# A change to a kernel

A Trainium2 kernel in raw Bass. Each change is traced through the code before it is run; then its result is given, and at the end why.

## The inputs

From the reference program:

~~~python
D_MODEL = 1024
BATCH = 1
SEQ = 256
DEPTH = 1
CHUNK = 64
D_MIX = D_MODEL
D_GMLP = D_MIX // 2
GMLP_GROUPS = 4
GMLP_GROUP_W = D_GMLP // GMLP_GROUPS
SGU_BLOCK = 128
D_DIFF = D_MIX - D_GMLP
DIFF_HEADS = 4
DIFF_QK_DIM = D_DIFF // DIFF_HEADS // 2
DIFF_V_DIM = 2 * DIFF_QK_DIM
Q_BLOCK = 128
REL_BUCKETS = 32
REL_MAX_DIST = 128
N_EXPERTS = 32
TOP_K = 4
D_EXPERT = D_MODEL
SWIGLU_ALPHA = 1.702
SWIGLU_LIMIT = 7.0
MOE_BLOCK = 256
NORM_EPS = 1e-5
NEG_INF = -1e30
D_IN = 2 * D_GMLP + 2 * D_DIFF + DIFF_HEADS * DIFF_V_DIM
kernel_name = 'hybrid_gmlp_diffattn_moe'
F32 = jnp.float32
_drawn_inputs = setup_inputs
def setup_inputs(seed: int = 0) -> dict:
    key = jax.random.key(seed)
    ks = jax.random.split(key, 24)
    nrm = lambda k, shape: jax.random.normal(k, shape, F32)
    L = DEPTH
    return {
        'x': nrm(ks[0], (BATCH, SEQ, D_MODEL)),
        'rel_bias_table': 0.5 * nrm(ks[1], (REL_BUCKETS, DIFF_HEADS)),
        'mix_norm_g': 1.0 + 0.02 * nrm(ks[2], (L, D_MODEL)),
        'w_in': nrm(ks[3], (L, D_MODEL, D_IN)) * D_MODEL ** -0.5,
        'sgu_ln_g': 1.0 + 0.02 * nrm(ks[4], (L, D_GMLP)),
        'sgu_ln_b': 0.02 * nrm(ks[5], (L, D_GMLP)),
        'sgu_w': nrm(ks[6], (L, GMLP_GROUPS, SGU_BLOCK, SGU_BLOCK)) * SGU_BLOCK ** -0.5,
        'sgu_b': 1.0 + 0.1 * nrm(ks[7], (L, GMLP_GROUPS, SGU_BLOCK)),
        'gmlp_out_g': 1.0 + 0.02 * nrm(ks[8], (L, D_GMLP)),
        'lambda_q1': 0.1 * nrm(ks[9], (L, DIFF_QK_DIM)),
        'lambda_k1': 0.1 * nrm(ks[10], (L, DIFF_QK_DIM)),
        'lambda_q2': 0.1 * nrm(ks[11], (L, DIFF_QK_DIM)),
        'lambda_k2': 0.1 * nrm(ks[12], (L, DIFF_QK_DIM)),
        'diff_subln_g': 1.0 + 0.02 * nrm(ks[13], (L, DIFF_V_DIM)),
        'w_out': nrm(ks[14], (L, D_MIX, D_MODEL)) * D_MIX ** -0.5,
        'ffn_norm_g': 1.0 + 0.02 * nrm(ks[15], (L, D_MODEL)),
        'router_w': nrm(ks[16], (L, D_MODEL, N_EXPERTS)) * D_MODEL ** -0.5,
        'router_b': 0.01 * nrm(ks[17], (L, N_EXPERTS)),
        'w_mlp1': nrm(ks[18], (L, N_EXPERTS, D_MODEL, 2 * D_EXPERT)) * D_MODEL ** -0.5,
        'b_mlp1': 0.01 * nrm(ks[19], (L, N_EXPERTS, 2 * D_EXPERT)),
        'w_mlp2': nrm(ks[20], (L, N_EXPERTS, D_EXPERT, D_MODEL)) * D_EXPERT ** -0.5,
        'b_mlp2': 0.01 * nrm(ks[21], (L, N_EXPERTS, D_MODEL)),
        'final_norm_g': 1.0 + 0.02 * nrm(ks[22], (D_MODEL,)),
    }
def setup_inputs(seed=0):
    import zlib
    import numpy as np
    out = dict(_drawn_inputs(seed))
    spreads = {}
    factors = {'sgu_ln_g': 9.859,
     'sgu_ln_b': 24.857,
     'lambda_q1': 3.291,
     'lambda_k1': 7.332,
     'diff_subln_g': 12.237,
     'router_b': 10.609,
     'b_mlp1': 29.171,
     'b_mlp2': 21.78,
     'final_norm_g': 22.656,
     'gmlp_out_g': 10.293,
     'lambda_k2': 8.654,
     'sgu_b': 3.602,
     'ffn_norm_g': 3.864}
    for name, (base, spread) in spreads.items():
        noise = np.random.default_rng([zlib.crc32(name.encode()), seed]).standard_normal(out[name].shape)
        drawn = base * np.exp(spread * noise) if base else spread * noise
        out[name] = __import__('jax').numpy.asarray(drawn.astype(out[name].dtype))
    for name, factor in factors.items():
        out[name] = (out[name] * factor).astype(out[name].dtype)
    return out
~~~

## The kernel

This version passes the check below. Parts that the changes do not touch are left out, as marked.

~~~python
import math
import numpy as np
import concourse.bass as bass
from concourse import mybir
from contextlib import ExitStack
TOKENS, D = 256, 1024
P = 128
TT = TOKENS // P
KC = D // P
GM = 512
GROUPS = 4
HEADS, QK = 4, 64
BUCKETS, MAX_DIST = 32, 128
EXPERTS, TOP_K = 32, 4
SLOTS = 64
MAX_EXTRA = (TOKENS * TOP_K - 1) // SLOTS
EPS = 1e-5
LIMIT, ALPHA = 7.0, 1.702
LAM_INIT = 0.8 - 0.6 * math.exp(0.0)
MASKED = -1e30
WARM = (40, 8, 8, 8, 18)
REL = 384
def bucket_onehot():
    rel = np.arange(REL) - (TOKENS - 1)
    side = BUCKETS // 2
    exact = side // 2
    n = np.abs(rel)
    nf = np.maximum(n, 1).astype(np.float32)
    far = exact + (np.log(nf / np.float32(exact)) / np.float32(math.log(MAX_DIST / exact))
                   * np.float32(side - exact)).astype(np.int32)
    bucket = np.where(rel > 0, side, 0) + np.where(n < exact, n, np.minimum(far, side - 1))
    return (np.arange(BUCKETS)[:, None] == bucket[None, :]).astype(np.float32)
def hybrid_block_kernel(nc, a, out):
    f32, bf16, i32, u32 = mybir.dt.float32, mybir.dt.bfloat16, mybir.dt.int32, mybir.dt.uint32
    ALU = mybir.AluOpType
    ACT = mybir.ActivationFunctionType
    AX = mybir.AxisListType.X
    ds = bass.ds
    rel_scratch = nc.dram_tensor("rel_scratch", (HEADS, REL), f32, kind="Internal").ap()
    x_d = a["x"].rearrange("b (t p) d -> p (b t) d", p=P)
    out_d = out.rearrange("b (t p) d -> p (b t) d", p=P)
    w_in_d = a["w_in"].rearrange("l (k p) n -> p (l k) n", p=P)
    w_out_d = a["w_out"].rearrange("l (k p) n -> p (l k) n", p=P)
    router_w_d = a["router_w"].rearrange("l (k p) n -> p (l k) n", p=P)
    w1_d = a["w_mlp1"].rearrange("l e (k p) n -> (l e) p k n", p=P)
    w2_d = a["w_mlp2"].rearrange("l e (k p) n -> (l e) p k n", p=P)
    ctx = ExitStack()
    with ctx:
        def sb(name, shape, dt=f32):
            return ctx.enter_context(nc.sbuf_tensor(name, shape, dt))
        def sem(name):
            return ctx.enter_context(nc.semaphore(name))
# ... lines 53 to 55 left out
        N_WIN = 3
        WIN = KC * 512
        win_space = sb("win_space", [P, N_WIN * WIN])
        first_w2 = [None, None]
        first_w2[0] = win_space[:, 2 * WIN:3 * WIN].rearrange("p (k n) -> p k n", n=D)
        def win_slot(s):
            at = (0, 2, 1)[s] * WIN
            return win_space[:, at:at + WIN].rearrange("p (k n) -> p k n", k=KC)
        taken = [0]
        def early(width, parts=P):
            taken[0] += width
            assert taken[0] <= KC * D
            return w2_ring[0:parts, taken[0] - width:taken[0]]
# ... lines 69 to 71 left out
        LW = P + TOKENS
        probs = early(2 * HEADS * LW).rearrange("p (h m k) -> p h m k", h=HEADS, m=2)
        used = [0]
        def late(width, parts=P):
            used[0] += width
            assert used[0] <= 2 * WIN
            return win_space[0:parts, used[0] - width:used[0]]
# ... lines 79 to 82 left out
        b2_sb = late(D, EXPERTS)
        final_g = late(D)
        top_hot = late(TT * TOP_K * EXPERTS).rearrange("p (t k e) -> p t k e", t=TT, k=TOP_K)
        top_gated = late(TT * TOP_K * EXPERTS).rearrange("p (t k e) -> p t k e", t=TT, k=TOP_K)
# ... lines 87 to 96 left out
        IW = 256
# ... lines 98 to 118 left out
        VR = 25
# ... lines 120 to 128 left out
        before = sb("before", [P, P])
# ... lines 130 to 148 left out
        def cols(n):
            columns[0] += n
            return columns[0] - n
        S_X, S_MAX, S_NEG, S_SUM, S_BN, S_MV, S_LN = cols(2), cols(16), cols(16), cols(16), cols(12), cols(4), cols(2)
        S_HEAD, S_GATE, S_X2, S_TOP, S_GSUM, S_X3 = cols(8), cols(2), cols(4), cols(2), cols(2), cols(4)
        def st(c, n=1):
            return stats[:, c:c + n]
        ps = ctx.enter_context(nc.psum_tensor("ps", [P, 8, 512], f32))
# ... lines 157 to 159 left out
        def moe_ps(t, half):
            return ps[:, 4 + 2 * t + half, :]
# ... lines 162 to 164 left out
        router_in, b1_in, late_in = sem("router_in"), sem("b1_in"), sem("late_in")
        rel_stored, rel_loaded, stored = sem("rel_stored"), sem("rel_loaded"), sem("stored")
        U1, U2 = 8, 4
        UNITS = U1 + U2
# ... lines 169 to 197 left out
        act_turned, act_t_ready, y_ready = sem("act_turned"), sem("act_t_ready"), sem("y_ready")
        moe_done, x3_ready, y_out = sem("moe_done"), sem("x3_ready"), sem("y_out")
        y_out_late = sem("y_out_late")
        last_squares, last_mean, last_root = sem("last_squares"), sem("last_mean"), sem("last_root")
        last_scale, x3_scaled = sem("last_scale"), sem("x3_scaled")
        block = ctx.enter_context(nc.Block())
        def load_first_w2(eng, v):
            return eng.dma_start(first_w2[v], w2_d[0, :, v * KC // 2:(v + 1) * KC // 2, :])
        def load_unit(eng, e, u):
            if u < U1:
                n = KC // U1
                dst, src = w1[:, u * n:(u + 1) * n, :], w1_d
            else:
                n, v = KC // U2, u - U1
                dst, src = w2[:, v * n:(v + 1) * n, :], w2_d
                u = v
            if not isinstance(e, int):
                view = src[ds(e, 1), :, u * n:(u + 1) * n, :].rearrange("e p k n -> (e p) k n")
            else:
                view = src[e, :, u * n:(u + 1) * n, :]
            return eng.dma_start(dst, view)
        W_IN_ORDER = [3, 2, 4, 1, 0]
        @block.sync
        def _(sp):
            for t in range(TT):
                sp.dma_start(x[:, t, :], x_d[:, t, :]).then_inc(x_in[t], 16)
            lambdas = list(enumerate(("lambda_q1", "lambda_k1", "lambda_q2", "lambda_k2")))
            for n, name in lambdas[:2]:
                sp.dma_start(lam_rows[:, n, :], a[name]).then_inc(lam_in, 16)
# ... lines 227 to 253 left out
            sp.wait_ge(sgu_turned, 1)
            for u in range(U1, UNITS):
                load_unit(sp, 1, u).then_inc(unit_in[u], 16)
            sp.wait_ge(zu_done, TT)
            load_first_w2(sp, 0).then_inc(first_w2_in[0], 16)
            sp.wait_ge(mixed_done, 4)
            sp.dma_start(b2_sb, a["b_mlp2"][0]).then_inc(late_in, 16)
            sp.dma_start(final_g, bass.AP(a["final_norm_g"].tensor, 0, [[0, P], [1, D]])).then_inc(late_in, 16)
            for u in range(U1):
                sp.wait_ge(units_used, u + 1)
                load_unit(sp, 1, u).then_inc(unit_in[u], 16)
            with sp.Fori(2, EXPERTS) as e:
                for u in range(UNITS):
                    sp.wait_ge(units_used, e * UNITS + (u + 1 - UNITS))
                    load_unit(sp, e, u).then_inc(unit_in[u], 16)
            sp.wait_ge(jobs_ready, 1)
            more = sp.value_load(n_extra[0:1, 0:1], min_val=0, max_val=MAX_EXTRA)
            with sp.If(more > 0):
                with sp.Fori(0, MAX_EXTRA) as j:
                    e = sp.value_load(job_i[0:1, 0, ds(j, 1)], min_val=0, max_val=EXPERTS - 1)
                    for u in range(UNITS):
                        sp.wait_ge(units_used, j * UNITS + (EXPERTS - 1) * UNITS + u + 1)
                        load_unit(sp, e, u).then_inc(unit_in[u], 16)
            for t in range(TT):
                for half, ready in enumerate((y_out, y_out_late)):
                    c = slice(half * 512, (half + 1) * 512)
                    sp.wait_ge(ready, t + 1)
                    sp.dma_start(out_d[:, t, c], h[:, t, c]).then_inc(stored, 16)
            sp.wait_ge(stored, 16 * 2 * TT)
        @block.gpsimd
        def _(pool):
            g = nc.gpsimd
            made = [0]
            def step(ins):
                made[0] += 1
                ins.then_inc(pool_step, 1)
            def settle():
                pool.wait_ge(pool_step, made[0])
            pool.dma_start(vec_rows[16:20, :], a["gmlp_out_g"].rearrange("l (k p) -> (l k) p", p=P)).then_inc(vec_more_in, 16)
            pool.dma_start(vec_rows[20:21, :], a["diff_subln_g"]).then_inc(vec_more_in, 16)
            pool.dma_start(rel_table, a["rel_bias_table"]).then_inc(rel_in, 16)
            step(g.memset(ident[:, :], 0.0))
            step(g.memset(flip[:, :], 0.0))
            settle()
            g.affine_select(out=ident[:, :], in_=ident[:, :], compare_op=ALU.not_equal, fill=1.0,
                            base=0, pattern=[[-1, P]], channel_multiplier=1).then_inc(consts, 1)
            pool.dma_start(onehot_sb, a["bucket_onehot"]).then_inc(rel_in, 16)
            g.affine_select(out=flip[:, :], in_=flip[:, :], compare_op=ALU.not_equal, fill=1.0,
                            base=1 - P, pattern=[[1, P]], channel_multiplier=1).then_inc(consts, 1)
            step(g.memset(before[:, :], 1.0))
            step(g.memset(pick[:, :], 0.0))
            step(g.memset(routes[:, EXPERTS, :], 0.0))
            step(g.iota(slot_no[:, :, :], pattern=[[0, 2], [1, SLOTS]], base=1, channel_multiplier=0,
                        allow_small_or_imprecise_dtypes=True))
            step(g.iota(expert_no[:, :], pattern=[[1, EXPERTS]], base=0, channel_multiplier=0,
                        allow_small_or_imprecise_dtypes=True))
            step(g.iota(job_no[:, :], pattern=[[1, MAX_EXTRA]], base=0, channel_multiplier=0,
                        allow_small_or_imprecise_dtypes=True))
            settle()
            step(g.affine_select(out=before[:, :], in_=before[:, :], compare_op=ALU.is_gt, fill=0.0,
                                 base=0, pattern=[[1, P]], channel_multiplier=-1))
            for part in range(3):
                settle()
                step(g.affine_select(out=pick[:, :], in_=pick[:, :], compare_op=ALU.not_equal, fill=1.0,
                                     base=-part * EXPERTS, pattern=[[-1, EXPERTS]], channel_multiplier=1))
            pool.wait_ge(b1_in, 48)
            step(g.tensor_copy(b1_parts[:, :], b1_raw))
            settle()
            step(g.tensor_tensor(b1_rest[EXPERTS:2 * EXPERTS, :], b1_raw[EXPERTS:2 * EXPERTS, :],
                                 b1_parts[EXPERTS:2 * EXPERTS, :], ALU.subtract))
            step(g.tensor_tensor(b1_rest[2 * EXPERTS:, :], b1_raw[2 * EXPERTS:, :],
                                 b1_parts[2 * EXPERTS:, :], ALU.subtract))
            settle()
            step(g.tensor_copy(b1_parts[EXPERTS:2 * EXPERTS, :], b1_rest[EXPERTS:2 * EXPERTS, :]))
            step(g.tensor_copy(b1_parts[2 * EXPERTS:, :], b1_rest[2 * EXPERTS:, :]))
            settle()
            step(g.tensor_tensor(b1_raw[2 * EXPERTS:, :], b1_rest[2 * EXPERTS:, :],
                                 b1_parts[2 * EXPERTS:, :], ALU.subtract))
            settle()
            g.tensor_copy(b1_parts[2 * EXPERTS:, :], b1_raw[2 * EXPERTS:, :]).then_inc(b1_split, 1)
            pool.wait_ge(b1_split, 1)
            for t in range(TT):
                pool.wait_ge(h2_turned, 2 * t + 2)
                pool.wait_ge(h_split, 2 * t + 1)
                g.tensor_tensor(h[:, t, :], h[:, t, :], h_parts[:, 0, t, :], ALU.subtract).then_inc(h_rest, 1)
                pool.wait_ge(h_split, 2 * t + 2)
                g.tensor_tensor(h_parts[:, 2, t, :], h[:, t, :], h_parts[:, 1, t, :], ALU.subtract).then_inc(h_low, 1)
        @block.scalar
        def _(act):
            s = nc.scalar
            made = [0]
            def link(ins):
                made[0] += 1
                ins.then_inc(act_step, 1)
                act.wait_ge(act_step, made[0])
            act.dma_start(vec_rows[0:8, :], a["mix_norm_g"].rearrange("l (k p) -> (l k) p", p=P)).then_inc(vec_in, 16)
            act.dma_start(vec_rows[8:16, :], a["ffn_norm_g"].rearrange("l (k p) -> (l k) p", p=P)).then_inc(vec_in, 16)
            act.dma_start(vec_rows[21:25, :], a["sgu_b"][0]).then_inc(vec_in, 16)
            act.wait_ge(eps_ready, 1)
            link(s.activation(st(S_X), eps[:, :], ACT.Sqrt))
            for t in range(TT):
                act.wait_ge(x_in[t], 16)
                link(s.activation(junk[:, :], x[:, t, :], ACT.Square, accum_out=st(S_X + t)))
                s.activation(st(S_X + t), st(S_X + t), ACT.Sqrt, bias=eps[:, :], scale=1.0 / D).then_inc(root, 1)
            act.wait_ge(rel_made, 1)
            s.activation(rel_row, ps[0:HEADS, 5, 0:REL], ACT.Copy).then_inc(rel_row_ready, 1)
            act.wait_ge(rel_row_ready, 1)
            act.dma_start(rel_scratch, rel_row).then_inc(rel_stored, 16)
            act.wait_ge(rel_stored, 16)
            act.dma_start(rel_rev, bass.AP(rel_scratch.tensor, 0, [[1, P], [REL, HEADS], [1, TOKENS]])).then_inc(rel_loaded, 16)
            act.wait_ge(x_turned, 4)
            act.dma_start(ln_g, bass.AP(a["sgu_ln_g"].tensor, 0, [[0, P], [1, GM]])).then_inc(ln_in, 16)
# ... lines 366 to 368 left out
            for n in range(4):
                act.wait_ge(kq_done, n + 1)
                dst = (k_t if n < 2 else q_t)[:, 2 * (n % 2):2 * (n % 2) + 2, :]
                s.activation(dst.rearrange("p h k -> p (h k)"), ps[:, n, :], ACT.Copy,
                             scale=1.0 if n < 2 else QK ** -0.5).then_inc(kq_ready, 1)
            for t in range(TT):
                act.wait_ge(v_done, t + 1)
                s.activation(v_sb[:, t, :], ps[:, 4 + t, :], ACT.Copy).then_inc(v_ready, 1)
            def exps(hd):
                for t in range(TT):
                    for m in range(2):
                        n = 4 * hd + 2 * t + m
                        act.wait_ge(biased, n + 1)
                        lo, hi = (0, P) if t == 0 else (P, LW)
                        row = probs[:, hd, m, lo:hi]
                        s.activation(row, row, ACT.Exp, bias=st(S_NEG + n),
                                     accum_out=st(S_SUM + n)).then_inc(exps_done, 1)
# ... lines 386 to 401 left out
            act.wait_ge(act_step, made[0])
            s.activation(st(S_HEAD, 8), st(S_HEAD, 8), ACT.Sqrt, bias=eps[:, :], scale=1.0 / P).then_inc(root, 1)
            for t in range(TT):
                act.wait_ge(zu_done, t + 1)
                s.activation(gate_u[:, t, :], ps[:, t, :], ACT.Gelu).then_inc(z_active, 1)
            for t in range(TT):
                act.wait_ge(sgu_out, t + 1)
                link(s.activation(junk[:, 0:GM], gate_u[:, t, :], ACT.Square, accum_out=st(S_GATE + t)))
            s.activation(st(S_GATE, 2), st(S_GATE, 2), ACT.Sqrt, bias=eps[:, :], scale=1.0 / GM).then_inc(root, 1)
            def half_squares(t, half):
                act.wait_ge(x2_ready, 2 * t + half + 1)
                return s.activation(junk[:, half * 512:(half + 1) * 512], x[:, t, half * 512:(half + 1) * 512], ACT.Square,
                                    accum_out=st(S_X2 + 2 * t + half)).then_inc(half_square, 1)
            def second_root(t):
                act.wait_ge(half_square, 2 * t + 2)
                act.wait_ge(half_mean, t + 1)
                s.activation(st(S_X2 + 2 * t + 1), st(S_X2 + 2 * t + 1), ACT.Sqrt, bias=st(S_X2 + 2 * t),
                             scale=1.0 / D).then_inc(root, 1)
            def high(t):
                act.wait_ge(mixed_done, 3)
                act.wait_ge(h2_ready, 2 * t + 2)
                s.activation(h_parts[:, 0, t, :], h[:, t, :], ACT.Copy).then_inc(h_split, 1)
            def middle(t):
                act.wait_ge(h_rest, t + 1)
                s.activation(h_parts[:, 1, t, :], h[:, t, :], ACT.Copy).then_inc(h_split, 1)
            half_squares(0, 0)
            half_squares(0, 1)
# ... lines 429 to 440 left out
            def expert_pass(n):
                act.wait_ge(glu_ready, n + 1)
                s.activation(sig, glu, ACT.Sigmoid, scale=ALPHA).then_inc(sig_ready, 1)
                act.wait_ge(scatter_turned, n + 1)
                s.activation(scatter.rearrange("p t s -> p (t s)"), up_ps[:, 1, 0:TT * P], ACT.Copy).then_inc(scatter_ready, 1)
                act.wait_ge(act_turned, n + 1)
                s.activation(act_t.rearrange("p c s -> p (c s)"), up_ps[:, 0, :], ACT.Copy).then_inc(act_t_ready, 1)
                act.wait_ge(units_used, n * UNITS + UNITS)
                s.activation(y_sb, y_ps, ACT.Copy).then_inc(y_ready, 1)
            with act.Fori(0, EXPERTS) as e:
                expert_pass(e)
            act.wait_ge(jobs_ready, 1)
            more = act.value_load(n_extra[0:1, 0:1], min_val=0, max_val=MAX_EXTRA)
            with act.If(more > 0):
                with act.Fori(EXPERTS, EXPERTS + MAX_EXTRA) as n:
                    expert_pass(n)
            link(s.activation(st(S_X), eps[:, :], ACT.Sqrt))
            for t in range(TT):
                for half in range(2):
                    act.wait_ge(x3_ready, 2 * t + half + 1)
                    c = slice(half * 512, (half + 1) * 512)
                    s.activation(junk[:, c], x[:, t, c], ACT.Square, accum_out=st(S_X3 + 2 * t + half)).then_inc(last_squares, 1)
                act.wait_ge(last_squares, 2 * t + 2)
                act.wait_ge(last_mean, t + 1)
                r = st(S_X3 + 2 * t + 1)
                s.activation(r, r, ACT.Sqrt, bias=st(S_X3 + 2 * t), scale=1.0 / D).then_inc(last_root, 1)
                act.wait_ge(last_scale, t + 1)
                act.wait_ge(x3_scaled, 2 * t + 2)
                s.activation(h[:, t, 512:D], h[:, t, 512:D], ACT.Copy, scale=r).then_inc(y_out_late, 1)
        @block.vector
        def _(dve):
            v = nc.vector
            made = [0]
            def link(ins):
                made[0] += 1
                ins.then_inc(dve_step, 1)
                dve.wait_ge(dve_step, made[0])
            def turned_out(bank, k0, t, scale):
                return v.tensor_tensor(feat_t[:, k0:k0 + 4, t * P:(t + 1) * P],
                                       ps[:, bank, :].rearrange("p (k s) -> p k s", k=4),
                                       scale.unsqueeze(2).broadcast_to([P, 4, P]), ALU.mult)
            v.memset(eps[:, :], EPS).then_inc(eps_ready, 1)
            v.memset(ones[:, :], 1.0).then_inc(eps_ready, 1)
            for t in range(TT):
                dve.wait_ge(root, t + 1)
                link(v.reciprocal(st(S_X + t), st(S_X + t)))
                v.tensor_scalar(h[:, t, :], x[:, t, :], st(S_X + t), None, ALU.mult).then_inc(x_normed, 1)
            dve.wait_ge(vec_turned, 1)
            link(v.tensor_copy(vec_cols[:, :], ps[:, 4, 0:VR]))
            v.tensor_scalar(subln_g, subln_g, 1.0 - LAM_INIT, None, ALU.mult).then_inc(vec_ready, 1)
            dve.wait_ge(vec_ready, 1)
            for n in range(4):
                dve.wait_ge(x_turned, n + 1)
                turned_out(n, 4 * (n % 2), n // 2, mix_g[:, 4 * (n % 2):4 * (n % 2) + 4]).then_inc(feat_ready, 1)
            dve.wait_ge(lam_in, 64)
            for n in range(2):
                v.tensor_tensor_reduce(out=lam_work[:, 0:QK], in0=lam_rows[:, 2 * n, :], in1=lam_rows[:, 2 * n + 1, :],
                                       scale=1.0, scalar=0.0, op0=ALU.mult, op1=ALU.add,
                                       accum_out=lam_work[:, QK + n:QK + n + 1]).then_inc(lam_sums, 1)
                dve.wait_ge(lam_sums, n + 1)
# ... lines 501 to 504 left out
            link(v.tensor_tensor(lam_work[:, QK + 4:QK + 5], lam_work[:, QK + 3:QK + 4], lam_work[:, QK + 2:QK + 3], ALU.subtract))
            v.tensor_scalar(lam_work[:, QK + 5:QK + 6], lam_work[:, QK + 4:QK + 5], -LAM_INIT, None, ALU.add).then_inc(lam_one, 1)
            for n in range(2):
                dve.wait_ge(rel_flipped, n + 1)
# ... lines 509 to 514 left out
            def bias_head(hd):
                for t in range(TT):
                    for m in range(2):
# ... lines 518 to 522 left out
                        link(v.tensor_tensor_reduce(
                            out=probs[:, hd, m, lo:hi], in0=ps[:, bank, lo:hi],
                            in1=rel_bias[:, hd, (P if t == 0 else 0):TOKENS], scale=1.0, scalar=-3e38,
                            op0=ALU.add, op1=ALU.max, accum_out=st(S_MAX + n)))
                        v.tensor_scalar(st(S_NEG + n), st(S_MAX + n), -1.0, None, ALU.mult).then_inc(biased, 1)
            def mix_head(hd):
                dve.wait_ge(exps_done, 4 * hd + 4)
                r = st(S_SUM + 4 * hd, 4)
                link(v.reciprocal(r, r))
                for t in range(TT):
                    c = S_SUM + 4 * hd + 2 * t
                    link(v.tensor_scalar(st(c + 1), st(c + 1), neg_lam[:, :], None, ALU.mult))
                    lo, hi = (0, P) if t == 0 else (P, LW)
                    p1, p2 = probs[:, hd, 0, lo:hi], probs[:, hd, 1, lo:hi]
                    link(v.tensor_scalar(p1, p1, st(c), None, ALU.mult))
                    v.scalar_tensor_tensor(out=p1, in0=p2, scalar=st(c + 1), in1=p1,
                                           op0=ALU.mult, op1=ALU.add).then_inc(attn_ready, 1)
            def turn_head(hd):
                dve.wait_ge(attn_turned, hd + 1)
                v.tensor_copy(attn_t[:, hd % 2, :], ps[:, hd, 0:LW]).then_inc(attn_t_ready, 1)
# ... lines 543 to 556 left out
            for t in range(TT):
                gv = gate_v[:, t, :]
                link(v.tensor_scalar(gv, gv, st(S_MV + 2 * t), st(S_LN + t), ALU.subtract, ALU.mult))
                link(v.tensor_tensor(gv, gv, ln_g, ALU.mult))
                v.tensor_tensor(gv, gv, ln_b, ALU.add).then_inc(ln_done, 1)
            dve.wait_ge(root, 4)
            link(v.reciprocal(st(S_HEAD, 8), st(S_HEAD, 8)))
            for t in range(TT):
                v.tensor_tensor(heads_out[:, t, :].rearrange("p (h d) -> p h d", h=HEADS),
                                ps[:, 4 + t, :].rearrange("p (h d) -> p h d", h=HEADS),
                                st(S_HEAD + 4 * t, 4).unsqueeze(2).broadcast_to([P, HEADS, P]),
                                ALU.mult).then_inc(mix_normed, 1)
            for t in range(TT):
                dve.wait_ge(mix_turned, t + 1)
# ... lines 571 to 581 left out
            for t in range(TT):
                v.tensor_scalar(gate_u[:, t, :], gate_u[:, t, :], st(S_GATE + t), None, ALU.mult).then_inc(mix_normed, 1)
            for t in range(TT):
                dve.wait_ge(mix_turned, 3 + t)
                turned_out(t, 0, t, gmlp_g).then_inc(feat_ready, 1)
            def residual(n):
                dve.wait_ge(mixed_done, n + 1)
                t, half = n // 2, n % 2
                c = slice(half * 512, (half + 1) * 512)
                v.tensor_tensor(x[:, t, c], ps[:, 4 + n, :], x[:, t, c], ALU.add).then_inc(x2_ready, 1)
            def half_root(t):
                dve.wait_ge(half_square, 2 * t + 1)
                c = st(S_X2 + 2 * t)
                v.tensor_scalar(c, c, 1.0 / D, EPS, ALU.mult, ALU.add).then_inc(half_mean, 1)
            def second_norm(t):
                dve.wait_ge(root, 6 + t)
                r = st(S_X2 + 2 * t + 1)
                link(v.reciprocal(r, r))
                for half in range(2):
                    c = slice(half * 512, (half + 1) * 512)
                    v.tensor_scalar(h[:, t, c], x[:, t, c], r, None, ALU.mult).then_inc(h2_ready, 1)
            def features(n):
                dve.wait_ge(h2_turned, n + 1)
                turned_out(n, 4 * (n % 2), n // 2, ffn_g[:, 4 * (n % 2):4 * (n % 2) + 4]).then_inc(h2_feat, 1)
            def choose(t):
                dve.wait_ge(router_done, t + 1)
                link(v.tensor_tensor(logits[:, t, :], ps[:, 4 + t, 0:EXPERTS], router_b[:, :], ALU.add))
                link(v.max(top_v[:, t, :], logits[:, t, :]))
                link(v.max_index(top_i[:, t, :], top_v[:, t, :], logits[:, t, :]))
                link(v.tensor_copy(top_f[:, t, :], top_i[:, t, :]))
                link(v.tensor_tensor(top_hot[:, t], expert_no[:, :].unsqueeze(1).broadcast_to([P, TOP_K, EXPERTS]),
                                     top_f[:, t, 0:TOP_K].unsqueeze(2).broadcast_to([P, TOP_K, EXPERTS]), ALU.is_equal))
                v.tensor_reduce(out=chosen[:, t, :], in_=top_hot[:, t].rearrange("p k e -> p e k"), op=ALU.add,
                                axis=AX).then_inc(chosen_ready, 1)
                v.tensor_scalar(st(S_TOP + t), top_v[:, t, 0:1], -1.0, None, ALU.mult).then_inc(top_ready, 1)
            for n in range(2):
                residual(n)
# ... lines 619 to 635 left out
            for t in range(TT):
                ins = v.scalar_tensor_tensor(out=routes[:, 0:EXPERTS, t], in0=ps[:, 6, t * EXPERTS:(t + 1) * EXPERTS],
                                             scalar=1.0, in1=chosen[:, t, :], op0=ALU.add, op1=ALU.mult)
            link(ins)
            def one_hots(route):
                for t in range(TT):
                    ins = v.tensor_scalar(hot[:, t, :], slot_no[:, 0, :], route[:, t:t + 1], None, ALU.is_equal)
                ins.then_inc(hot_ready, 1)
            def gated_hots(n, half=0):
                if not (isinstance(n, int) and n == 0):
                    dve.wait_ge(scatter_turned, n)
                for t in range(TT):
                    ins = v.tensor_scalar(hot_gated[:, t, :], slot_no[:, :, :].rearrange("p j s -> p (j s)"),
                                          route_now[:, half, t:t + 1], route_now[:, half, 2 + t:3 + t], ALU.is_equal, ALU.mult)
                ins.then_inc(gated_ready, 1)
            def gathered_out(n):
                dve.wait_ge(gather_done, n + 1)
                v.tensor_tensor(gathered_t, gather_ps, ffn_g.unsqueeze(2).broadcast_to([P, KC, SLOTS]), ALU.mult).then_inc(gathered_ready, 1)
            def swiglu(n, between=None):
                dve.wait_ge(units_used, n * UNITS + U1)
                if between:
                    between()
                v.tensor_scalar(glu, up_ps[:, :, 0::2], LIMIT, None, ALU.min).then_inc(glu_ready, 1)
                v.tensor_scalar(lin, up_ps[:, :, 1::2], LIMIT, -LIMIT, ALU.min, ALU.max).then_inc(lin_ready, 1)
                dve.wait_ge(sig_ready, n + 1)
                v.tensor_tensor(sig, sig, glu, ALU.mult).then_inc(prod_ready, 1)
                dve.wait_ge(prod_ready, n + 1)
                v.scalar_tensor_tensor(out=act_in, in0=lin, scalar=1.0, in1=sig, op0=ALU.add, op1=ALU.mult).then_inc(act_ready, 1)
            one_hots(routes[:, 0, :])
            dve.wait_ge(top_exps, 2)
            link(v.reciprocal(st(S_GSUM, 2), st(S_GSUM, 2)))
            link(v.tensor_tensor(gates[:, :, :], gates[:, :, :], st(S_GSUM, 2).unsqueeze(2).broadcast_to([P, TT, TOP_K]), ALU.mult))
            link(v.tensor_tensor(top_gated, top_hot, gates[:, :, :].unsqueeze(3).broadcast_to([P, TT, TOP_K, EXPERTS]), ALU.mult))
            gathered_out(0)
            v.tensor_reduce(out=gated, in_=top_gated.rearrange("p t k e -> p t e k"), op=ALU.add, axis=AX).then_inc(gates_ready, 1)
            dve.wait_ge(gates_ready, 1)
            link(v.tensor_copy(routes[:, 0:EXPERTS, 2:4].rearrange("p e t -> p t e"), gated))
            dve.wait_ge(counts_done, 1)
            cnt = ps[:, 7, 0:EXPERTS]
            link(v.tensor_scalar(extra[:, 0, :], cnt, float(SLOTS), None, ALU.is_gt))
            for k in (2, 3):
                link(v.tensor_scalar(extra[:, 1, :], cnt, float(k * SLOTS), None, ALU.is_gt))
                link(v.tensor_tensor(extra[:, 0, :], extra[:, 0, :], extra[:, 1, :], ALU.add))
            link(v.tensor_tensor_scan(extra[:, 2, :], ones[:, 0:EXPERTS], extra[:, 0, :], 0.0, ALU.mult, ALU.add))
            ends = extra[:, 2, :].unsqueeze(1).broadcast_to([P, MAX_EXTRA, EXPERTS])
            link(v.tensor_tensor(extra_hot, ends, job_no[:, :].unsqueeze(2).broadcast_to([P, MAX_EXTRA, EXPERTS]), ALU.is_le))
            link(v.tensor_reduce(out=job_f[:, 0, :], in_=extra_hot, op=ALU.add, axis=AX))
            link(v.tensor_tensor(extra_hot, extra_hot, ends, ALU.mult))
            link(v.tensor_reduce(out=job_f[:, 1, :], in_=extra_hot, op=ALU.max, axis=AX))
            link(v.tensor_tensor(job_f[:, 2, :], job_no[:, :], job_f[:, 1, :], ALU.subtract))
            link(v.tensor_scalar(job_f[:, 3, :], job_f[:, 2, :], 1.0, float(SLOTS), ALU.add, ALU.mult))
            link(v.tensor_copy(job_i[:, 1, :], job_f[0:1, 0, :]))
            link(v.tensor_scalar(job_i[:, 0, :], job_f[0:1, 0, :], float(EXPERTS - 1), None, ALU.min))
            v.tensor_copy(n_extra[:, :], extra[0:1, 2, EXPERTS - 1:EXPERTS]).then_inc(jobs_ready, 1)
            def main_pass(e, last):
                v.tensor_copy(route_now[:, :, :], routes[:, ds(e, 2), :] if not isinstance(e, int) else routes[:, e:e + 2, :]).then_inc(route_step, 1)
                dve.wait_ge(route_step, e + 1)
                if not last:
                    one_hots(route_now[:, 1, :])
                gated_hots(e)
                def next_pick():
                    src = pick[:, ds(e + 1, 1)] if not isinstance(e, int) else pick[:, e + 1:e + 2]
                    v.tensor_copy(pick_now[:, :], src.broadcast_to([3 * EXPERTS, SLOTS])).then_inc(pick_ready, 1)
                swiglu(e, None if last else next_pick)
                if not last:
                    gathered_out(e + 1)
            main_pass(0, False)
            dve.wait_ge(gates_turned, 1)
            v.tensor_copy(gated_t, ps[0:EXPERTS, 5, 0:TOKENS]).then_inc(gates_t_ready, 1)
            with dve.Fori(1, EXPERTS - 1) as e:
                main_pass(e, False)
            main_pass(EXPERTS - 1, True)
            dve.wait_ge(jobs_ready, 1)
            more = dve.value_load(n_extra[0:1, 0:1], min_val=0, max_val=MAX_EXTRA)
            with dve.If(more > 0):
                with dve.Fori(0, MAX_EXTRA) as j:
                    n = j + EXPERTS
                    row = dve.value_load(job_i[0:1, 1, ds(j, 1)], min_val=0, max_val=EXPERTS)
                    e = dve.value_load(job_i[0:1, 0, ds(j, 1)], min_val=0, max_val=EXPERTS - 1)
                    v.tensor_copy(route_now[:, 1:2, :], routes[:, ds(row, 1), :]).then_inc(route_step, 1)
                    dve.wait_ge(route_step, j * 2 + EXPERTS + 1)
                    v.tensor_scalar(route_now[:, 1, 0:TT], route_now[:, 1, 0:TT], job_f[:, 3, ds(j, 1)], None, ALU.subtract).then_inc(route_step, 1)
                    dve.wait_ge(route_step, j * 2 + EXPERTS + 2)
                    one_hots(route_now[:, 1, :])
                    v.tensor_copy(pick_now[:, :], pick[:, ds(e, 1)].broadcast_to([3 * EXPERTS, SLOTS])).then_inc(pick_ready, 1)
                    gated_hots(n, half=1)
                    gathered_out(n)
                    swiglu(n)
            dve.wait_ge(late_in, 32)
            for t in range(TT):
                for half in range(2):
                    dve.wait_ge(moe_done, 2 * t + half + 1)
                    c = slice(half * 512, (half + 1) * 512)
                    v.tensor_tensor(x[:, t, c], moe_ps(t, half), x[:, t, c], ALU.add).then_inc(x3_ready, 1)
                    if half == 1:
                        dve.wait_ge(last_squares, 2 * t + 1)
                        m = st(S_X3 + 2 * t)
                        v.tensor_scalar(m, m, 1.0 / D, EPS, ALU.mult, ALU.add).then_inc(last_mean, 1)
                    dve.wait_ge(x3_ready, 2 * t + half + 1)
                    v.tensor_tensor(h[:, t, c], x[:, t, c], final_g[:, c], ALU.mult).then_inc(x3_scaled, 1)
                dve.wait_ge(last_root, t + 1)
                r = st(S_X3 + 2 * t + 1)
                v.reciprocal(r, r).then_inc(last_scale, 1)
                dve.wait_ge(last_scale, t + 1)
                dve.wait_ge(x3_scaled, 2 * t + 1)
                v.tensor_scalar(h[:, t, 0:512], h[:, t, 0:512], r, None, ALU.mult).then_inc(y_out, 1)
        @block.tensor
        def _(pe):
            mm = nc.tensor.matmul
            def turn(dst, src, n=P):
                return nc.tensor.transpose(dst, src, ident[0:n, 0:n])
            def keep_warm(bank, count):
                w = ones[:, :].bitcast(bf16)
                for _ in range(count):
                    mm(ps[:, bank, 0:2 * P], w[:, 0:P], w, start=True, stop=True)
            pe.wait_ge(eps_ready, 2)
            keep_warm(7, WARM[0])
            pe.wait_ge(consts, 1)
            for n in range(4):
                t = n // 2
                pe.wait_ge(x_normed, t + 1)
                for c in range(4):
                    k = 4 * (n % 2) + c
                    last = turn(ps[:, n, c * P:(c + 1) * P], h[:, t, k * P:(k + 1) * P])
                last.then_inc(x_turned, 1)
                if n == 1:
                    pe.wait_ge(vec_in, 48)
                    pe.wait_ge(vec_more_in, 32)
                    turn(ps[:, 4, 0:VR], vec_rows[:, :], VR).then_inc(vec_turned, 1)
            keep_warm(6, WARM[4])
            pe.wait_ge(feat_ready, 4)
            for s in range(2):
# ... lines 768 to 788 left out
            def rows_product(banks, slot, count, done):
                pe.wait_ge(win_in[slot], 16 * count)
                for t in range(TT):
                    for k in range(KC):
                        last = mm(ps[:, banks[t], :], feat_t[:, k, t * P:(t + 1) * P], win_slot(slot)[:, k, :],
                                  start=(k == 0), stop=(k == KC - 1))
                    last.then_inc(done, 1)
# ... lines 796 to 803 left out
            for hd in range(HEADS):
                if hd == 3:
                    pe.wait_ge(v_ready, 2)
                for t in range(TT):
                    lo, n = (0, P) if t == 0 else (P, TOKENS)
                    for m in range(2):
                        rows = slice(m * QK, (m + 1) * QK)
                        last = mm(ps[:, (6, 0, 2, 4)[hd] + m, lo:lo + n], q_t[rows, hd, t * P:(t + 1) * P],
                                  k_t[rows, hd, 0:n], start=True, stop=True)
# ... lines 813 to 815 left out
            def head_turn(hd):
                pe.wait_ge(attn_ready, 2 * hd + 2)
                for c in range(LW // P):
                    last = turn(ps[:, hd, c * P:(c + 1) * P], probs[:, hd, 0, c * P:(c + 1) * P])
                last.then_inc(attn_turned, 1)
            def head_values(hd):
                pe.wait_ge(attn_t_ready, hd + 1)
                c = slice(hd * P, (hd + 1) * P)
                b = hd % 2
                mm(ps[:, 4, c], attn_t[:, b, 0:P], v_sb[:, 0, c], start=True, stop=True)
                mm(ps[:, 5, c], attn_t[:, b, P:2 * P], v_sb[:, 0, c], start=True, stop=False)
                return mm(ps[:, 5, c], attn_t[:, b, 2 * P:LW], v_sb[:, 1, c], start=False, stop=True)
# ... lines 828 to 851 left out
            def mixed(n, ks):
                t, half = n // 2, n % 2
                for k in ks:
                    last = mm(ps[:, 4 + n, :], feat_t[:, k, t * P:(t + 1) * P],
                              win_slot((2, 0)[half])[:, k, :], start=(k == 4), stop=(k == 3))
                return last
# ... lines 858 to 867 left out
            def second_turn(n):
                pe.wait_ge(h2_ready, n + 1)
                for c in range(4):
                    k = 4 * (n % 2) + c
                    last = turn(ps[:, n, c * P:(c + 1) * P], h[:, n // 2, k * P:(k + 1) * P])
                last.then_inc(h2_turned, 1)
            def router(t):
                pe.wait_ge(x2_ready, t + 1)
                for k in range(KC):
                    if k % 4 == 0:
                        pe.wait_ge(h2_feat, 2 * t + k // 4 + 1)
                    last = mm(ps[:, 4 + t, 0:EXPERTS], feat_t[:, k, t * P:(t + 1) * P],
                              router_w[:, k, :], start=(k == 0), stop=(k == KC - 1))
                last.then_inc(router_done, 1)
# ... lines 882 to 888 left out
            router(0)
            keep_warm(0, WARM[1])
            second_turn(2)
            second_turn(3)
            router(1)
            keep_warm(3, WARM[2])
            pe.wait_ge(consts, 2)
            pe.wait_ge(b1_split, 1)
# ... lines 897 to 903 left out
            mm(ps[:, 7, 0:EXPERTS], ones[:, :], chosen[:, 1, :], start=False, stop=True).then_inc(counts_done, 1)
            def gates_product():
                pe.wait_ge(gates_t_ready, 1)
                pe.wait_ge(late_in, 32)
                for t in range(TT):
                    for half in range(2):
                        mm(moe_ps(t, half), gated_t[:, t * P:(t + 1) * P], b2_sb[:, half * 512:(half + 1) * 512],
                           start=False, stop=False, skip_group_check=True)
            def gather(n):
                pe.wait_ge(hot_ready, n + 1)
                for k in range(KC):
                    for t in range(TT):
                        for part in range(3):
                            last = mm(gather_ps[:, k, :], h_parts[:, part, t, k * P:(k + 1) * P], hot[:, t, :],
                                      start=(t == 0 and part == 0), stop=(t == TT - 1 and part == 2))
                last.then_inc(gather_done, 1)
            def up_bias(n):
                if not (isinstance(n, int) and n == 0):
                    pe.wait_ge(scatter_ready, n)
                pe.wait_ge(pick_ready, n + 1)
                for i in range(2):
                    for j in range(2):
                        c = 512 * (2 * i + j)
                        mm(up_ps[64 * j:64 * j + 64, i, :], pick_now[:, :], b1_parts[:, c:c + 512], start=True, stop=False)
            def up(n):
                pe.wait_ge(gathered_ready, n + 1)
                for u in range(U1):
                    pe.wait_ge(unit_in[u], n * 16 + 16)
                    for k in range(u * KC // U1, (u + 1) * KC // U1):
                        for i in range(2):
                            for j in range(2):
                                c = 512 * (2 * i + j)
                                last = mm(up_ps[64 * j:64 * j + 64, i, :], gathered_t[:, k, :], w1[:, k, c:c + 512],
                                          start=False, stop=(k == KC - 1))
                    last.then_inc(units_used, 1)
            def down(n):
                pe.wait_ge(act_t_ready, n + 1)
                for u in range(U2):
                    if isinstance(n, int) and n == 0:
                        pe.wait_ge(first_w2_in[u // 2], 16)
                    else:
                        pe.wait_ge(unit_in[U1 + u], n * 16)
                    for c in range(u * KC // U2, (u + 1) * KC // U2):
                        i, j2, b = c // 4, c // 2 % 2, c % 2
                        for j in range(2):
                            last = mm(y_ps[64 * j:64 * j + 64, :], act_t[:, 2 * i + b, 64 * j2:64 * j2 + 64],
                                      (first_w2[c // 4][:, c % 4] if isinstance(n, int) and n == 0 else w2[:, c])
                                      [:, 512 * j:512 * j + 512], start=(c == 0), stop=(c == KC - 1))
                    last.then_inc(units_used, 1)
            def turn_scatter(n):
                pe.wait_ge(gated_ready, n + 1)
                pe.wait_ge(lin_ready, n + 1)
                for t in range(TT):
                    last = turn(up_ps[:, 1, t * P:(t + 1) * P], hot_gated[:, t, :])
                last.then_inc(scatter_turned, 1)
            def turn_act(n):
                pe.wait_ge(act_ready, n + 1)
                for i in range(2):
                    for b in range(2):
                        q = 2 * i + b
                        last = turn(up_ps[:, 0, q * P:(q + 1) * P], act_in[:, i, b * P:(b + 1) * P])
                last.then_inc(act_turned, 1)
            def combine(n, opens=False, done=None):
                pe.wait_ge(y_ready, n + 1)
                pe.wait_ge(scatter_ready, n + 1)
                for t in range(TT):
                    for half in range(2):
                        rows = slice(64 * half, 64 * half + 64)
                        ins = mm(moe_ps(t, half), scatter[rows, t, :], y_sb[rows, :], start=opens, stop=False,
                                 skip_group_check=True)
                        if done:
                            ins.then_inc(done, 1)
            def main_pass(e, first=False, last=False):
                if last:
                    gates_product()
                if not first:
                    up_bias(e)
                if last:
                    combine(e - 1)
                up(e)
                if isinstance(e, int) and e == 1:
                    pe.wait_ge(jobs_ready, 1)
                    pe.wait_ge(gates_t_ready, 1)
                    combine(0, opens=True)
                elif not first and not last:
                    combine(e - 1)
                if not last:
                    gather(e + 1)
                turn_scatter(e)
                turn_act(e)
                down(e)
            up_bias(0)
            keep_warm(3, WARM[3])
            pe.wait_ge(h_split, 2 * TT)
            pe.wait_ge(h_low, TT)
            gather(0)
            main_pass(0, first=True)
            pe.wait_ge(gates_ready, 1)
            for t in range(TT):
                last = turn(ps[0:EXPERTS, 5, t * P:(t + 1) * P], gated[:, t, :])
            last.then_inc(gates_turned, 1)
            main_pass(1)
            with pe.Fori(2, EXPERTS - 1) as e:
                main_pass(e)
            main_pass(EXPERTS - 1, last=True)
            pe.wait_ge(jobs_ready, 1)
            more = pe.value_load(n_extra[0:1, 0:1], min_val=0, max_val=MAX_EXTRA)
            with pe.If(more > 0):
                with pe.Fori(EXPERTS, EXPERTS + MAX_EXTRA) as n:
                    combine(n - 1)
                    gather(n)
                    up_bias(n)
                    up(n)
                    turn_scatter(n)
                    turn_act(n)
                    down(n)
                pe.wait_ge(y_ready, EXPERTS + MAX_EXTRA)
                pe.wait_ge(scatter_ready, EXPERTS + MAX_EXTRA)
            combine(EXPERTS - 1, done=moe_done)
_INS = ["x", "rel_bias_table", "mix_norm_g", "w_in", "sgu_ln_g", "sgu_ln_b", "sgu_w", "sgu_b", "gmlp_out_g",
        "lambda_q1", "lambda_k1", "lambda_q2", "lambda_k2", "diff_subln_g", "w_out", "ffn_norm_g",
        "router_w", "router_b", "w_mlp1", "b_mlp1", "w_mlp2", "b_mlp2", "final_norm_g"]
def kernel(**inputs):
    import concourse.bacc as bacc
    from concourse.bass_utils import run_bass_kernel_spmd
    nc = bacc.Bacc("TRN2", target_bir_lowering=False, num_devices=1)
    arrays = {name: np.ascontiguousarray(inputs[name]) for name in _INS}
    arrays["bucket_onehot"] = bucket_onehot()
    ins = {name: nc.dram_tensor(f"in_{name}", v.shape, mybir.dt.from_np(v.dtype), kind="ExternalInput").ap()
           for name, v in arrays.items()}
    out = nc.dram_tensor("y", (1, TOKENS, D), mybir.dt.float32, kind="ExternalOutput").ap()
    hybrid_block_kernel(nc, ins, out)
    got = run_bass_kernel_spmd(nc, [{f"in_{name}": v for name, v in arrays.items()}], core_ids=[0])
    return got.results[0]["y"]
~~~

## The check

Each version is built for the chip and then run in the instruction-level simulator with its race detector on. The run must end, and the outputs must be finite and agree with the reference within bounds. A version can fail by a data race, a semaphore race, a deadlock, NaN or inf, wrong values, a read of memory that it has not written, or a refusal by the build. The simulator fills memory that was never written with NaN and refuses most reads of bytes that still belong to an earlier tile.

## Change 1, to the kernel above

~~~diff
--- before.py
+++ after.py
@@ -18,7 +18,7 @@
 LIMIT, ALPHA = 7.0, 1.702
 LAM_INIT = 0.8 - 0.6 * math.exp(0.0)
 MASKED = -1e30
-WARM = (40, 8, 8, 8, 18)
+WARM = (40, 8, 8, 8, 18, 8, 6, 6)
 REL = 384
 def bucket_onehot():
     rel = np.arange(REL) - (TOKENS - 1)
@@ -275,10 +275,8 @@
                         sp.wait_ge(units_used, j * UNITS + (EXPERTS - 1) * UNITS + u + 1)
                         load_unit(sp, e, u).then_inc(unit_in[u], 16)
             for t in range(TT):
-                for half, ready in enumerate((y_out, y_out_late)):
-                    c = slice(half * 512, (half + 1) * 512)
-                    sp.wait_ge(ready, t + 1)
-                    sp.dma_start(out_d[:, t, c], h[:, t, c]).then_inc(stored, 16)
+                sp.wait_ge(y_out, t + 1)
+                sp.dma_start(out_d[:, t, 0:512], h[:, t, 0:512]).then_inc(stored, 16)
             sp.wait_ge(stored, 16 * 2 * TT)
         @block.gpsimd
         def _(pool):
@@ -338,6 +336,10 @@
                 g.tensor_tensor(h[:, t, :], h[:, t, :], h_parts[:, 0, t, :], ALU.subtract).then_inc(h_rest, 1)
                 pool.wait_ge(h_split, 2 * t + 2)
                 g.tensor_tensor(h_parts[:, 2, t, :], h[:, t, :], h_parts[:, 1, t, :], ALU.subtract).then_inc(h_low, 1)
+            pool.wait_ge(late_in, 32)
+            for t in range(TT):
+                pool.wait_ge(x3_ready, 2 * t + 2)
+                g.tensor_tensor(h[:, t, 512:D], x[:, t, 512:D], final_g[:, 512:D], ALU.mult).then_inc(x3_scaled, 1)
         @block.scalar
         def _(act):
             s = nc.scalar
@@ -465,8 +467,10 @@
                 r = st(S_X3 + 2 * t + 1)
                 s.activation(r, r, ACT.Sqrt, bias=st(S_X3 + 2 * t), scale=1.0 / D).then_inc(last_root, 1)
                 act.wait_ge(last_scale, t + 1)
-                act.wait_ge(x3_scaled, 2 * t + 2)
+                act.wait_ge(x3_scaled, t + 1)
                 s.activation(h[:, t, 512:D], h[:, t, 512:D], ACT.Copy, scale=r).then_inc(y_out_late, 1)
+                act.wait_ge(y_out_late, t + 1)
+                act.dma_start(out_d[:, t, 512:D], h[:, t, 512:D]).then_inc(stored, 16)
         @block.vector
         def _(dve):
             v = nc.vector
@@ -721,24 +725,22 @@
                     gated_hots(n, half=1)
                     gathered_out(n)
                     swiglu(n)
-            dve.wait_ge(late_in, 32)
             for t in range(TT):
                 for half in range(2):
                     dve.wait_ge(moe_done, 2 * t + half + 1)
                     c = slice(half * 512, (half + 1) * 512)
                     v.tensor_tensor(x[:, t, c], moe_ps(t, half), x[:, t, c], ALU.add).then_inc(x3_ready, 1)
-                    if half == 1:
-                        dve.wait_ge(last_squares, 2 * t + 1)
-                        m = st(S_X3 + 2 * t)
-                        v.tensor_scalar(m, m, 1.0 / D, EPS, ALU.mult, ALU.add).then_inc(last_mean, 1)
-                    dve.wait_ge(x3_ready, 2 * t + half + 1)
-                    v.tensor_tensor(h[:, t, c], x[:, t, c], final_g[:, c], ALU.mult).then_inc(x3_scaled, 1)
+                dve.wait_ge(last_squares, 2 * t + 1)
+                m = st(S_X3 + 2 * t)
+                v.tensor_scalar(m, m, 1.0 / D, EPS, ALU.mult, ALU.add).then_inc(last_mean, 1)
+            dve.wait_ge(late_in, 32)
+            for t in range(TT):
                 dve.wait_ge(last_root, t + 1)
                 r = st(S_X3 + 2 * t + 1)
                 v.reciprocal(r, r).then_inc(last_scale, 1)
                 dve.wait_ge(last_scale, t + 1)
-                dve.wait_ge(x3_scaled, 2 * t + 1)
-                v.tensor_scalar(h[:, t, 0:512], h[:, t, 0:512], r, None, ALU.mult).then_inc(y_out, 1)
+                v.scalar_tensor_tensor(out=h[:, t, 0:512], in0=x[:, t, 0:512], scalar=r, in1=final_g[:, 0:512],
+                                       op0=ALU.mult, op1=ALU.mult).then_inc(y_out, 1)
         @block.tensor
         def _(pe):
             mm = nc.tensor.matmul
@@ -974,8 +976,6 @@
                         if done:
                             ins.then_inc(done, 1)
             def main_pass(e, first=False, last=False):
-                if last:
-                    gates_product()
                 if not first:
                     up_bias(e)
                 if last:
@@ -990,8 +990,14 @@
                 if not last:
                     gather(e + 1)
                 turn_scatter(e)
+                if last:
+                    keep_warm(2, WARM[5])
                 turn_act(e)
+                if last:
+                    keep_warm(2, WARM[6])
                 down(e)
+                if last:
+                    keep_warm(2, WARM[7])
             up_bias(0)
             keep_warm(3, WARM[3])
             pe.wait_ge(h_split, 2 * TT)
@@ -1003,6 +1009,7 @@
                 last = turn(ps[0:EXPERTS, 5, t * P:(t + 1) * P], gated[:, t, :])
             last.then_inc(gates_turned, 1)
             main_pass(1)
+            gates_product()
             with pe.Fori(2, EXPERTS - 1) as e:
                 main_pass(e)
             main_pass(EXPERTS - 1, last=True)
~~~

### Trace

**Step 1. The diff, hunk by hunk.**
- `WARM` grows from 5 to 8 entries, adding counts 8, 6, 6.
- SP output loop: only `h[:, t, 0:512]` is stored, after `y_out`. The closing wait `stored` 16 * 2 * TT = 64 stays.
- Pool tail: waits for `late_in` 32 and `x3_ready` 2t+2, writes `h[:, t, 512:D]`, increments `x3_scaled`.
- ACT tail: the `x3_scaled` wait becomes t+1. A wait on `y_out_late` and a DMA of the upper half that increments `stored` are added.
- DVE tail: one t loop becomes two. The first has the residual adds and `last_mean`. The second has reciprocal, `last_scale`, and a fused scale into `h[:, t, 0:512]`.
- PE: `gates_product()` moves from the last pass to just after `main_pass(1)`. Three `keep_warm(2, ...)` calls go into the last pass.

**Step 2. WARM and the new keep_warm calls.** `WARM[5]`, `WARM[6]` and `WARM[7]` exist. Each matmul writes `ps[:, 2, 0:256]` from `ones` bitcast to bf16, which is 256 columns and inside one bank. Which expert buffer is bank 2? The definitions of `gather_ps`, `up_ps` and `y_ps` are among left-out lines. The printed lines show that `moe_ps` is banks 4 to 7, and that `keep_warm(3, WARM[3])` runs right after `up_bias(0)`, so bank 3 is not part of `up_ps`. If bank 2 is `gather_ps`, its last reader before these calls is `gathered_out(31)`, and `up(31)` waits for `gathered_ready` 32 on the same PE queue, so the access is ordered. If bank 2 were `y_ps`, the third call would meet ACT's copy of `y_ps`. The printed lines do not settle this, and nothing printed shows a fault.

**Step 3. gates_product moved.** The matmuls use `start=False` on banks 4 to 7. Has a first matmul opened those banks? `main_pass(1)` runs `combine(0, opens=True)`, with `start=True` for each of the four (t, half) banks. The Trainium skill states that a matmul without the first flag adds where the written bit is set, and that matmuls complete in program order. The product therefore adds to an opened sum. Its operands are covered by `gates_t_ready` 1 (DVE after `main_pass(0)`) and `late_in` 32 (both SP loads). SP issues those loads after `mixed_done` 4 and before any `units_used` wait, so PE cannot block on them. Later combines add on top. This closes.

**Step 4. Pool multiply.** The operands are `x`, `final_g` and `h`, all SBUF, so Pool may touch them. `x[:, t, 512:D]` is complete at `x3_ready` 2t+2: adds 1 and 2 for t=0, 3 and 4 for t=1. `final_g` is complete at `late_in` 32. Do older accesses of `h` still run? Pool's own last read increments `h_low`. PE waits for `h_low` TT before `gather(0)`, then later increments `moe_done`, DVE waits for that, and its `x3_ready` returns to Pool. ACT's `middle(t)` read ends with `h_split`, for which Pool waited. This closes through that chain.

**Step 5. x3_scaled, y_out_late and stored.** Only Pool now increments `x3_scaled`, once per t, matching ACT's t+1. ACT's in-place copy increments `y_out_late`, and ACT waits for it before issuing the DMA. Can `stored` be met early by increments from two queues? There are two SP DMAs and two ACT DMAs, 4 * 16 = 64, and the only wait asks for 64. The Trainium skill warns about intermediate values of a shared DMA semaphore, but here only the full total is awaited. The counts agree.

**Step 6. DVE fused operation.** `x[:, t, 0:512]` and `final_g[:, 0:512]` are SBUF inputs, and `r` is a `[P, 1]` scalar of the same engine's reciprocal, separated by `last_scale` t+1. DVE writes columns 0:512 of `h`, Pool and ACT columns 512:D, so they are disjoint. The operands are sound if the instruction is reached.

**Step 7. Is the second DVE loop reached?** DVE, t=0: after `moe_done` 1 and 2, `x3_ready` becomes 2. Then `dve.wait_ge(last_squares, 2 * t + 1)` asks for 1.

ACT, t=0: it waits for `x3_ready` 1 and 2, issues two squares, and `last_squares` becomes 2. DVE passes and raises `last_mean` to 1. ACT passes `last_squares` 2 and `last_mean` 1, and issues the root, so `last_root` becomes 1. ACT next executes `act.wait_ge(last_scale, t + 1)`, asking for 1.

DVE, t=1, still in the first loop: after `moe_done` 3 and 4, `x3_ready` becomes 4. Then `last_squares` must reach 2 * 1 + 1 = 3.

Who supplies the third square? Only ACT's loop body at t=1, half 0. ACT is still inside t=0, blocked on `last_scale` 1.

Who supplies `last_scale` 1? Only `v.reciprocal(r, r).then_inc(last_scale, 1)` in DVE's second loop, behind the blocked wait.

**Step 8. Could another line break the cycle?** The `last_squares` increments come only from ACT's Square in this loop, and the printed text has no other `last_scale` increment. The ACT hunk keeps squares, root, `last_scale` wait and copy in one t loop, and does not split them as DVE's loop was split. In the previous DVE code the reciprocal of t=0 stood before the t=1 adds, so `last_scale` 1 arrived before `last_squares` 3 was asked for. Waits block each engine's own stream, so neither engine can skip ahead.

**Step 9. Consequences.** `y_out` stays 0. SP stops at `sp.wait_ge(y_out, t + 1)` for t=0. Pool can finish both multiplies, since `x3_ready` reaches 4, but that feeds neither blocked semaphore. No output DMA is ever issued.

**Step 10. Weighing.** The bank 2 assignment is the only earlier open place, and it is merely undecided. The cycle between `last_squares` 3 and `last_scale` 1 is certain on every schedule and independent of the data and of the extra-job branch. The forecast is a deadlock in the final normalisation, with ACT held in t=0 and DVE held in t=1 of its first loop.

Verdict before the run: it deadlocks (chance of passing: 2 in 100).

### Result

The version deadlocked.

~~~text
DeadlockException: Deadlock detected!
simulate(): machine quiescent with 6 timeline(s) still parked — deadlock:
  Core 0: ACT waits for DVE, DVE waits for ACT.
  The program has branches, so an instruction said to be still to come may never run.
  Core 0: ACT is stuck at I-609 (EventSemaphore, just before kernel.py:471): last_scale (Sem218) is 0 and must be >= 1. DVE I-1133 (Reciprocal, kernel.py:740) would add 1, but comes 2 instructions after I-1130, where DVE is stuck; 1 more instruction would add to it.
  Core 0: DVE is stuck at I-1130 (TensorScalarPtr, kernel.py:735): last_squares (Sem215) is 2 and must be >= 3. ACT I-614 (Activation, kernel.py:464) would add 1, but comes 3 instructions after I-609, where ACT is stuck; 1 more instruction would add to it.
  Core 0: SP is stuck at I-349 (DMACopy, kernel.py:279): y_out (Sem213) is 0 and must be >= 1. DVE I-1135 (TensorScalarPtr, kernel.py:742) would add 1, but comes 3 instructions after I-1130, where DVE is stuck; 1 more instruction would add to it.
  Core 0: PE is stuck at I-2305 (EventSemaphore, just after kernel.py:974): barrier_Pool_Activation_PE_DVE_SP_release (Sem97) is 0 and must be >= 1. PL I-2312 (EventSemaphore) would add 4, but comes 1 instruction after I-2311, where PL is stuck.
  Core 0: PL is stuck at I-2311 (EventSemaphore, just after kernel.py:342): barrier_Pool_Activation_PE_DVE_SP_gather (Sem96) is 1 and must be >= 4. DVE I-2306 (Drain, just after kernel.py:742) would add 1, but comes 7 instructions after I-1130, where DVE is stuck; 2 more instructions would add to it.
~~~

## Trying a fix

Step 7 found this fault: ACT, inside t=0, waits for `last_scale` (0, needs 1), while DVE, at t=1 of its first loop, waits for `last_squares` (2, needs 3). The repair must let ACT issue both tokens' squares before any `last_scale` wait, keeping DVE's split.

~~~diff
--- before.py
+++ after.py
@@ -467,4 +467,6 @@
                 r = st(S_X3 + 2 * t + 1)
                 s.activation(r, r, ACT.Sqrt, bias=st(S_X3 + 2 * t), scale=1.0 / D).then_inc(last_root, 1)
+            for t in range(TT):
+                r = st(S_X3 + 2 * t + 1)
                 act.wait_ge(last_scale, t + 1)
                 act.wait_ge(x3_scaled, t + 1)
~~~

ACT now issues four squares and two roots before `last_scale`, so DVE reaches its second loop. The `last_squares` 2 and `last_mean` 1 waits still order the reuse of `junk`. Each scale redefines `r`, and DVE's read of `x` is ordered through `last_root`. `stored` still totals 64. The remaining risk is a race: the warm matmuls in bank 2, whose owner is not printed, or Pool's new write of `h`. Both look ordered. Chance of passing: 88 in 100.

The patched version passed the check.

The run confirms that the cycle is gone and that the forecast's bank 2 and `h` risks raise nothing in the simulator; no hunk was tested alone, and the patched version was not run on a chip. The patch cures the fault and keeps DVE's split. It gives up starting the t=0 upper-half scale and store before ACT's t=1 squares and root. "both tokens' squares" asks slightly too much: the third square alone would satisfy `last_squares` 3.

## Why change 1 failed

The deciding rule is that each engine's stream stops at its own unmet wait, so an increment that stands behind such a wait cannot help to release it. Before the change, DVE's t=0 reciprocal stood ahead of its t=1 wait, so ACT left t=0 first. A chip would likewise hang (not run); the Trainium skill's "Debugging Trainium Hangs" lists unsatisfiable semaphore waits as a cause.

The trace in hindsight. The forecast was right. Steps 7 and 8 decided it and hold. Step 9's claim that Pool finishes both multiplies fits the message, which has Pool stuck at the end barrier. Its "No output DMA is ever issued" also holds: SP waits on `y_out` 0, and ACT stands before its first store. Step 2 rested on left-out bank definitions. The patched version changes none of the `keep_warm` calls, the moved `gates_product()`, Pool's multiply or the shared `stored` count, and its pass settles those doubts for the simulator only.

To carry over. When a loop on one engine is split so that a later iteration's wait comes before an earlier iteration's increment, run the partner engine's loop for t=0 and t=1 and check that it does not wait for that increment before supplying what the split loop now asks for.
